# A change to a kernel

A Trainium2 kernel in raw Bass. Each change is traced through the code before it is run; then its result is given, and at the end why.

## The inputs

From the reference program:

~~~python
D_MODEL = 1024
BATCH = 1
SEQ = 256
DEPTH = 2
DEC_BATCH = 8
DEC_SEQ = 16
PAST_LEN = 256
CHUNK = 64
N_HEADS = 16
HEAD_DIM = D_MODEL // N_HEADS
D_FF = 2816
CONV_K = 31
N_A = DEPTH // 2
N_B = DEPTH - N_A
N_SUB = 3
ALPHA = float((2 * DEPTH) ** 0.25)
BETA = float((8 * DEPTH) ** -0.25)
Q_BLOCK = 128
LN_EPS = 1e-5
kernel_name = 'yoco_conformer_fox_stream_step'
_drawn_inputs = setup_inputs
def setup_inputs(seed: int = 0) -> dict:
    key = jax.random.key(seed)
    ks = jax.random.split(key, 40)
    n = lambda i, shape, s: jax.random.normal(ks[i], shape, jnp.float32) * s
    D = D_MODEL
    return {
        'x_prompt': n(0, (BATCH, SEQ, D), 1.0),
        'x_sample': n(1, (DEC_BATCH, DEC_SEQ, D), 1.0),
        'cache_conv': n(2, (N_A, DEC_BATCH, CONV_K - 1, D), 0.5),
        'cache_k': n(3, (DEC_BATCH, PAST_LEN, N_HEADS, HEAD_DIM), 1.0),
        'cache_v': n(4, (DEC_BATCH, PAST_LEN, N_HEADS, HEAD_DIM), BETA),
        'cache_logf': jax.nn.log_sigmoid(3.0 + n(5, (DEC_BATCH, PAST_LEN, N_HEADS), 1.0)),
        'c_prompt': n(6, (BATCH, D), 1.0),
        'c_sample': n(7, (DEC_BATCH, D), 1.0),
        'w_ada': n(8, (DEPTH, D, N_SUB * 3 * D), 0.1 * D ** -0.5),
        'b_ada': n(9, (DEPTH, N_SUB * 3 * D), 0.01),
        'ln_g': 1.0 + n(10, (DEPTH, N_SUB, D), 0.01),
        'ln_b': n(11, (DEPTH, N_SUB, D), 0.01),
        'ffn_w_gate': n(12, (DEPTH, 2, D, D_FF), D ** -0.5),
        'ffn_w_up': n(13, (DEPTH, 2, D, D_FF), D ** -0.5),
        'ffn_w_down': n(14, (DEPTH, 2, D_FF, D), BETA * D_FF ** -0.5),
        'pw1_w': n(15, (N_A, D, 2 * D), D ** -0.5),
        'pw1_b': n(16, (N_A, 2 * D), 0.01),
        'dw_w': n(17, (N_A, CONV_K, D), CONV_K ** -0.5),
        'dw_b': n(18, (N_A, D), 0.01),
        'conv_ln_g': 1.0 + n(19, (N_A, D), 0.01),
        'conv_ln_b': n(20, (N_A, D), 0.01),
        'pw2_w': n(21, (N_A, D, D), BETA * D ** -0.5),
        'pw2_b': n(22, (N_A, D), 0.01),
        'w_ada_kv': n(23, (D, 2 * D), 0.1 * D ** -0.5),
        'b_ada_kv': n(24, (2 * D,), 0.01),
        'w_k': n(25, (D, D), D ** -0.5),
        'w_v': n(26, (D, D), BETA * D ** -0.5),
        'w_f': n(27, (D, N_HEADS), D ** -0.5),
        'b_f': jnp.linspace(1.0, 6.0, N_HEADS, dtype=jnp.float32) + n(28, (N_HEADS,), 0.01),
        'w_q': n(29, (N_B, D, D), D ** -0.5),
        'w_o': n(30, (N_B, D, D), BETA * D ** -0.5),
    }
def setup_inputs(seed=0):
    import zlib
    import numpy as np
    out = dict(_drawn_inputs(seed))
    spreads = {}
    factors = {'cache_logf': 8.0,
     'b_ada': 3.721,
     'pw1_b': 5.351,
     'dw_b': 8.0,
     'conv_ln_g': 8.0,
     'conv_ln_b': 8.0,
     'pw2_b': 7.823,
     'b_ada_kv': 3.964}
    for name, (base, spread) in spreads.items():
        noise = np.random.default_rng([zlib.crc32(name.encode()), seed]).standard_normal(out[name].shape)
        drawn = base * np.exp(spread * noise) if base else spread * noise
        out[name] = __import__('jax').numpy.asarray(drawn.astype(out[name].dtype))
    for name, factor in factors.items():
        out[name] = (out[name] * factor).astype(out[name].dtype)
    return out
~~~

## The kernel

This version passes the check below. Parts that the changes do not touch are left out, as marked.

~~~python
from contextlib import ExitStack
import numpy as np
import concourse.bass as bass
from concourse import mybir
F32 = mybir.dt.float32
F32R = mybir.dt.float32r
ALU = mybir.AluOpType
ACT = mybir.ActivationFunctionType
AX = mybir.AxisListType
P = 128
D = 1024
KT = D // P
SEQ = 256
DB, DS = 8, 16
T = SEQ + DB * DS
FF = 2816
FT = FF // P
PAST = 256
# ... lines 19 to 25 stand in the diff
ALPHA = float(4 ** 0.25)
EPS = 1e-5
UNIT = 1024
RING = 4
DOWN_K = ((0, 8), (8, 7), (15, 7))
FFN_UNITS = 2 * FT + 3 * KT
NK = PAST + DS
NEG = -1e30
U_FFN0 = 0
U_PW1 = U_FFN0 + FFN_UNITS
U_PW2 = U_PW1 + 2 * KT
U_FFN1 = U_PW2 + KT
U_K = U_FFN1 + FFN_UNITS
U_V = U_K + KT
U_FFN2 = U_V + KT
U_Q = U_FFN2 + FFN_UNITS
# ... lines 42 to 65 left out
def build_program(nc, W, ADA, par_d, con_d, x_d, c_d, conv_d, kt_d, v_d, lf_d, wf_d,
                  y_o, kT_o, v_o, lf_o, conv_o, ncp_d, ncs_d):
    with ExitStack() as ctx:
# ... lines 69 to 71 left out
        def sb(name, shape, dt=F32):
            n = int(np.prod(shape[1:])) * 4
# ... lines 74 to 80 left out
        hH = sb("hH", [P, KT, T], F32R)
# ... lines 82 to 89 left out
        BLK = KT * T * 4
# ... lines 91 to 97 left out
        diag = at("diag", [P, 2, TAPS_PE, P], hid + 3 * BLK)
        pacc = at("pacc", [P, 2, T], hid + 3 * BLK + 8192)
        assert 8 * TAPS_PE * P <= 8192
# ... lines 101 to 103 left out
        kv32 = at("kv32", [P, KT, T], hid + 2 * BLK)
        kF = at("kF", [P, KT, T], hid + 3 * BLK)
        vS = at("vS", [P, 3, D], hid + 4 * BLK)
        hH_off = hH.manual_sbuf_range[0]
# ... lines 108 to 144 left out
        rstd = sb("rstd", [P, T])
# ... lines 146 to 163 left out
        par_in, wf_in, con_in, x_in, c_in, convc_in, lf_in, conv_out = (sem(n) for n in (
            "par_in", "wf_in", "con_in", "x_in", "c_in", "convc_in", "lf_in", "conv_out"))
# ... lines 166 to 174 left out
        zs_done, mean_ok, zc_done, sq_done, sp_done, var_ok, sd_done, rs_done, zn_done = (sem(n) for n in (
            "zs_done", "mean_ok", "zc_done", "sq_done", "sp_done", "var_ok", "sd_done", "rs_done", "zn_done"))
        ab_done, hp_done, hs1_done, hs_done, hh_done, hl_done, xa_done = (sem(n) for n in (
            "ab_done", "hp_done", "hs1_done", "hs_done", "hh_done", "hl_done", "xa_done"))
# ... lines 179 to 182 left out
        prod = [sem(f"prod{i}") for i in range(4)]
        hidh = [sem(f"hidh{i}") for i in range(4)]
        hidl = [sem(f"hidl{i}") for i in range(4)]
        hist_ok, sig_done, u_done, tapP, tapS, convst_ok = (sem(n) for n in (
            "hist_ok", "sig_done", "u_done", "tapP", "tapS", "convst_ok"))
# ... lines 188 to 190 left out
        kf_done, vs_done, f_mm, lf_chain, lfe_done, lfg_done, ncum_done, lfo_done = (sem(n) for n in (
            "kf_done", "vs_done", "f_mm", "lf_chain", "lfe_done", "lfg_done", "ncum_done", "lfo_done"))
        kv_out, nc_out, fin_out = sem("kv_out"), sem("nc_out"), sem("fin_out")
# ... lines 194 to 203 left out
        M_S0, M_S1, M_PW2, M_S2, M_KV, M_S3, M_S4, M_O, M_S5 = range(9)
        FFN_M = [M_S0, M_S2, M_S3, M_S5]
        FFN_U = [U_FFN0, U_FFN1, U_FFN2, U_FFN3]
        FFN_LN = [0, 3, 4, 6]
# ... lines 208 to 223 left out
        def over_tokens(ap, k):
            return ap.unsqueeze(3).to_broadcast([P, k, DB, DS])
        block = ctx.enter_context(nc.Block())
        @block.sync
        def _(sp):
# ... lines 229 to 239 left out
            def ffn(fi):
                u, (c, na, nd) = FFN_U[fi], FFN_ADA[fi]
                if fi != 2:
                    w_units(u, RING, wait=fi > 0)
# ... lines 244 to 250 left out
                    with sp.Fori(0, 2) as i:
                        for dd in range(4):
                            ada_chunk(c + na + 4 * i + dd)
                            for j in range(3):
                                w_unit(u + 48 + 12 * i + 3 * dd + j, (3 * dd + j) % RING)
                else:
                    with sp.Fori(0, 5) as i:
                        w_units(u + 48 + RING * i, RING)
            sp.dma_start(craw[:], c_d).then_inc(c_in, 16)
            sp.dma_start(par[:], par_d).then_inc(par_in, 16)
            sp.dma_start(con[:], con_d).then_inc(con_in, 16)
            for c in range(FIRST_CHUNKS):
                sp.dma_start(land[:, c, 0], ADA[2 * c]).then_inc(land_in[c], 16)
                sp.dma_start(land[:, c, 1], ADA[2 * c + 1]).then_inc(land_in[c], 16)
# ... lines 265 to 271 stand in the diff
                ada_chunk(CH_S1 + 2 * i + 1)
                w_units(U_PW1 + RING + RING * i, RING)
            w_units(U_PW2 + RING, RING)
            sp.wait_ge(convst_ok, 1)
            sp.dma_start(conv_o, conv_st[:]).then_inc(conv_out, 16)
            ffn(1)
            sp.dma_start(lfS[:, :, 0:PAST], lf_d).then_inc(lf_in, 16)
            w_units(U_K + RING, RING)
            sp.wait_ge(ncum_done, NG)
            sp.dma_start(ncs_d, lfS[:]).then_inc(nc_out, 16)
            sp.dma_start(ncp_d, lfP[:]).then_inc(nc_out, 16)
            sp.dma_start(lf_o, lf_n[:]).then_inc(nc_out, 16)
            w_units(U_V, 3 * RING)
            sp.wait_ge(kf_done, KT)
            sp.dma_start(kT_o, kF[:]).then_inc(kv_out, 16)
            sp.wait_ge(vs_done, 6)
# ... lines 288 to 291 left out
            sp.wait_ge(nc_out, 48)
            sp.wait_ge(hl_done, 4 * M_S4 + 4)
            sp.wait_ge(xa_done, 5 * KT)
# ... lines 295 to 349 left out
        def _(pool):
# ... lines 351 to 361 left out
            def modulate(mi):
                n, _, _, kv = MODS[mi]
                dst = kv32 if mi in (3, 4) else h32
                pool.wait_ge(ab_done, mi + 1)
                for q in range(4):
                    ks = slice(2 * q, 2 * q + 2)
                    if n >= 0:
                        pool.wait_ge(zn_done, 4 * n + q + 1)
                    else:
                        pool.wait_ge(x_in, 16)
                    dd = streams(dst[:, ks, SEQ:T])
                    g.tensor_tensor(dd, streams(z[:, ks, SEQ:T]),
                                    over_tokens(Am[:, mi % 2, ks, 1:NG], 2), ALU.mult).then_inc(hs1_done, 1)
                    pool.wait_ge(hs1_done, 4 * mi + q + 1)
                    g.tensor_tensor(dd, dd, over_tokens(Bm[:, mi % 2, ks, 1:NG], 2), ALU.add)\
                        .then_inc(hs_done, 1)
            def residual(e):
                for k in range(KT):
                    c = e * KT + k
                    g.tensor_scalar(xa[:, k, :], z[:, k, :], gA[:, c:c + 1], bA[:, c:c + 1],
                                    ALU.mult, ALU.add).then_inc(xa_done, 1)
            modulate(0)
# ... lines 384 to 396 stand in the diff
                pool.wait_ge(z_ready, 2 + KT + d - 1)
                g0 = TAPS_POOL * d
                pool.wait_ge(prod_done, g0 + 2)
                s0 = TAPS_POOL * j
                g.tensor_tensor(pacc[:, j], tprod[:, s0 % PRODS], tprod[:, (s0 + 1) % PRODS], ALU.add)\
                    .then_inc(pacc_done, 2)
                for t in range(2, TAPS_POOL):
                    pool.wait_ge(prod_done, g0 + t + 1)
                    pool.wait_ge(pacc_done, PRODS + g0 + t)
                    g.tensor_tensor(pacc[:, j], pacc[:, j], tprod[:, (s0 + t) % PRODS], ALU.add)\
                        .then_inc(pacc_done, 1)
            def add_tile(d):
                pool.wait_ge(z_ready, 2 + KT + d + 1)
# ... lines 410 to 424 left out
            modulate(2)
            residual(2)
            sums(3)
            modulate(3)
            pool.wait_ge(f_mm, 1)
            pool.wait_ge(hl_done, 4 * M_KV + 4)
            modulate(4)
            residual(3)
            sums(4)
            modulate(5)
            residual(4)
            def pair_q(pr, s):
                for hh in range(2):
                    rows = slice(HD * hh, HD * hh + HD)
                    g.tensor_copy(qP[rows, s, hh, :], q32[rows, pr, 0:SEQ]).then_inc(qp_done, 1)
                    pool.wait_ge(qp_done, 2 * pr + hh + 1)
            def block_q(b, s):
                g.tensor_copy(knS[:, s], Kn[:, :, bass.ds(DS * b, DS)]).then_inc(qbd_done, 1)
                pool.wait_ge(qbd_done, 3 * b + 1)
                for hh in range(2):
                    rows = slice(HD * hh, HD * hh + HD)
# ... lines 446 to 466 left out
            modulate(6)
            residual(5)
            sums(6)
        @block.scalar
        def _(act):
            a = nc.scalar
            def refill(n, slot, wait_used=True):
                if wait_used:
                    act.wait_ge(w_used, n - (RING - 1))
                act.wait_ge(w_in[slot], landed(n, slot))
                a.activation(wH[:, slot, :], raw[:, slot, :], ACT.Copy).then_inc(w_hi, 1)
            def landed(n, slot):
                return 4 * n - 4 * slot + 16
            def ada_evac(c, bank=ADB):
                act.wait_ge(a_mm, c + 1)
                a.activation(adaS[:], bank[:, 0:256], ACT.Copy).then_inc(a_ev, 1)
            def ada_mods(c, bank=ADB):
                act.wait_ge(a_tr, c + 1)
                for j in range(2):
# ... lines 486 to 492 stand in the diff
                    a.activation(sq[:, 2 * q:2 * q + 2, :], z[:, 2 * q:2 * q + 2, :], ACT.Square)\
# ... lines 494 to 499 stand in the diff
                for q in range(4):
                    if mi is not None:
                        if mi == 0:
                            act.wait_ge(x_in, 16)
                        elif mi != 4:
                            act.wait_ge(zn_done, 4 * MODS[mi][0] + q + 1)
                        if mi != 4:
                            for k in (2 * q, 2 * q + 1):
                                op = a.activation(src[:, k, 0:SEQ], z[:, k, 0:SEQ], ACT.Identity,
                                                  bias=Bm[:, mi % 2, k, 0:1], scale=Am[:, mi % 2, k, 0:1])
                            op.then_inc(hp_done, 1)
                        act.wait_ge(hp_done, 4 * mi + q + 1)
                        act.wait_ge(hs_done, 4 * mi + q + 1)
                    a.activation(dst[:, 2 * q:2 * q + 2, :], src[:, 2 * q:2 * q + 2, :], ACT.Copy)\
                        .then_inc(hh_done, 1)
            def ffn(fi):
                u, (c, na, nd) = FFN_U[fi], FFN_ADA[fi]
                def gate_up(i, with_ada):
                    for j in range(2):
                        f, n = 2 * i + j, u + 4 * i + 2 * j
                        act.wait_ge(w_used, n + 1)
                        act.wait_ge(prod[fi], f + 1)
                        a.activation(sg[:, j, :], bank[2 * j][:, 0:T], ACT.Silu).then_inc(sg_done[fi], 1)
                        refill(n + RING, 2 * j)
                        refill(n + RING + 1, 2 * j + 1)
                        act.wait_ge(prod[fi], f + 3)
                        a.activation(hidH[:, f, :], tmp[:, j, :], ACT.Copy).then_inc(hidh[fi], 1)
# ... lines 527 to 531 left out
                with act.Fori(0, na) as i:
                    gate_up(i, True)
                if na < 11:
                    with act.Fori(na, 11) as i:
                        gate_up(i, False)
                if nd:
                    with act.Fori(0, 2) as i:
                        for dd in range(4):
                            for j in range(3):
                                refill(u + 48 + 12 * i + 3 * dd + j, (3 * dd + j) % RING)
                                if j == 0:
                                    ada_evac(c + na + 4 * i + dd)
                            ada_mods(c + na + 4 * i + dd)
                else:
# ... lines 546 to 552 stand in the diff
            act.wait_ge(con_in, 16)
# ... lines 554 to 562 stand in the diff
            with act.Fori(0, 4) as i:
                for j in range(2):
                    d, n = 2 * i + j, U_PW1 + 4 * i + 2 * j
                    act.wait_ge(cv_mm, d + 1)
                    for t in range(TAPS_PE):
                        op = a.activation(diag[:, j, t, :], ident, ACT.Identity, scale=pcol("dw_w", CK * d + t))
                    op.then_inc(diag_done, 1)
                    ada_evac(CH_S1 + d)
                    act.wait_ge(w_used, n + 2)
                    act.wait_ge(u_done, d + 1)
                    a.activation(sg[:, j, :], bank[2 * j + 1][:, 0:T], ACT.Sigmoid,
                                 bias=pcol("pw1_b", KT + d)).then_inc(sig_done, 1)
                    refill(n + RING, 2 * j)
                    refill(n + RING + 1, 2 * j + 1)
                    act.wait_ge(u_done, 2 + d + 1)
                    for t in range(TAPS_POOL):
                        k, slot = TAPS_PE + t, (TAPS_POOL * j + t) % PRODS
                        act.wait_ge(pacc_done, TAPS_POOL * d + t + 1)
                        w = pcol("dw_w", CK * d + k)
                        a.activation(tprod[:, slot, 0:SEQ], uP[:, d, k:k + SEQ], ACT.Identity, scale=w)
                        a.activation(tprod[:, slot, SEQ:T].rearrange("p (b t) -> p b t", b=DB),
# ... lines 584 to 590 stand in the diff
                    a.activation(h32[:, k, :], z[:, k, :], ACT.Silu, bias=pcol("cln_b", k),
                                 scale=pcol("cln_g", k)).then_inc(silu_done, 1)
                act.wait_ge(silu_done, 2 * q + 2)
                a.activation(hH[:, 2 * q:2 * q + 2, :], h32[:, 2 * q:2 * q + 2, :], ACT.Copy).then_inc(hh_done, 1)
# ... lines 595 to 601 stand in the diff
            split_h(M_KV, 3, kv32, kvH)
            act.wait_ge(lf_chain, 1)
            a.activation(lf_e[:], lf_e[:], ACT.Exp, scale=-1.0).then_inc(lfe_done, 1)
            act.wait_ge(lfe_done, 1)
            a.activation(lf_g[:], lf_e[:], ACT.Ln, bias=1.0).then_inc(lfg_done, 1)
            with act.Fori(0, 2) as i:
                for j in range(RING):
                    n = U_K + RING * i + j
# ... lines 610 to 615 stand in the diff
                    refill(n + RING, j)
# ... lines 617 to 624 stand in the diff
            act.wait_ge(xa_done, 5 * KT)
            with act.Fori(0, 2) as i:
                for j in range(RING):
                    n = U_Q + RING * i + j
                    act.wait_ge(w_used, n + 1)
                    a.activation(q32[:, RING * i + j, :], bank[j][:, 0:T], ACT.Copy, scale=HD ** -0.5)\
                        .then_inc(q_done, 1)
                    refill(n + RING, j)
            def soft(kind, i, j):
                J, slot = job(kind, i, j), j % 4
                act.wait_ge(nm_done, J + 1)
                if not isinstance(J, int) or J >= 4:
                    act.wait_ge(t_mm, J - 3)
                parts = 2 if kind == "p" else 1
# ... lines 639 to 654 left out
                    if with_ada and j == 2:
                        ada_evac(CH_S4 + i)
                    if with_ada and j == 3:
                        ada_mods(CH_S4 + i)
            act.wait_ge(q_done, KT)
            body("p", 0, True)
            with act.Fori(1, 4) as i:
                body("p", i, True)
            body("s", 0)
            with act.Fori(1, 4) as i:
                body("s", i)
            body("s", 4, scores=False)
            act.wait_ge(o_done, JP + JS)
            split_h(M_O, None, z, hH)
# ... lines 669 to 675 stand in the diff
                c = 6 * KT + k
                act.wait_ge(zn_done, 4 * 6 + k // 2 + 1)
                op = a.activation(z[:, k, :], z[:, k, :], ACT.Identity, bias=pcol("ln_b", c), scale=pcol("ln_g", c))
                if k % 2:
                    op.then_inc(y_done, 1)
        @block.vector
        def _(dve):
            v = nc.vector
            small = [0]
            def step(op):
                small[0] += 1
                op.then_inc(sm_done, 1)
                dve.wait_ge(sm_done, small[0])
            def refill(n, slot):
                dve.wait_ge(w_hi, n + 1)
                v.tensor_tensor(wL[:, slot, :], raw[:, slot, :], wH[:, slot, :].bitcast(F32), ALU.subtract)\
                    .then_inc(w_lo, 1)
            def normalise(n, meanwhile, h=None):
                dve.wait_ge(mean_ok, n + 1)
                for q in range(4):
                    ks = slice(2 * q, 2 * q + 2)
                    v.tensor_tensor(z[:, ks, :], z[:, ks, :],
                                    MEAN[:, 0:T].unsqueeze(1).to_broadcast([P, 2, T]), ALU.subtract)\
                        .then_inc(zc_done, 1)
                for q in range(4):
                    dve.wait_ge(sq_done, 4 * n + q + 1)
                    v.tensor_tensor(sq[:, 2 * q, :], sq[:, 2 * q, :], sq[:, 2 * q + 1, :], ALU.add)\
                        .then_inc(sp_done, 1)
                for mi in meanwhile:
                    prepare(mi)
# ... lines 706 to 718 stand in the diff
                shift, scale = mods[:, KT * vec:KT * vec + KT, :], mods[:, KT * vec + KT:KT * vec + 2 * KT, :]
                gg = pcol("ln_g", e * KT, KT).unsqueeze(2).to_broadcast([P, KT, NG])
                bb = pcol("ln_b", e * KT, KT).unsqueeze(2).to_broadcast([P, KT, NG])
                step(v.scalar_tensor_tensor(Am[:, mi % 2], scale, 1.0, gg, ALU.add, ALU.mult))
                step(v.scalar_tensor_tensor(Bm[:, mi % 2], scale, 1.0, bb, ALU.add, ALU.mult))
                v.tensor_tensor(Bm[:, mi % 2], Bm[:, mi % 2], shift, ALU.add).then_inc(ab_done, 1)
            def modulate(mi):
                dve.wait_ge(ab_done, mi + 1)
                for k in range(KT):
                    op = v.tensor_scalar(kv32[:, k, 0:SEQ], z[:, k, 0:SEQ], Am[:, mi % 2, k, 0:1],
                                         Bm[:, mi % 2, k, 0:1], ALU.mult, ALU.add)
                    if k % 2:
                        op.then_inc(hp_done, 1)
            def rest(m, src, hi, lo, q):
                ks = slice(2 * q, 2 * q + 2)
                dve.wait_ge(hh_done, 4 * m + q + 1)
                v.tensor_tensor(lo[:, ks, :], src[:, ks, :], hi[:, ks, :].bitcast(F32), ALU.subtract)\
                    .then_inc(hl_done, 1)
            def rest_h(m, src, hi, lo):
                for q in range(4):
                    rest(m, src, hi, lo, q)
            def gate(r):
                vec = GATE_VEC[r]
                dve.wait_ge(a_mod, 4 * (vec + 1))
                v.tensor_scalar(Gm[:, r % 2], mods[:, KT * vec:KT * vec + KT, :], 1.0,
                                1.0 if r in (1, 4) else 0.5, ALU.add, ALU.mult).then_inc(gm_done, 1)
                dve.wait_ge(gm_done, r + 1)
            def add_residual(r, d, src, par2, bias=None):
                G = Gm[:, r % 2]
                if bias is None:
                    v.scalar_tensor_tensor(z[:, d, 0:SEQ], src[:, 0:SEQ], G[:, d, 0:1], xa[:, d, 0:SEQ],
                                           ALU.mult, ALU.add)
                    v.tensor_tensor(epS[:, par2].rearrange("p (b t) -> p b t", b=DB),
                                    src[:, SEQ:T].rearrange("p (b t) -> p b t", b=DB),
                                    G[:, d, 1:NG].unsqueeze(2).to_broadcast([P, DB, DS]), ALU.mult)\
                        .then_inc(ep1_done, 1)
                else:
                    v.tensor_scalar(z[:, d, 0:SEQ], src[:, 0:SEQ], bias, G[:, d, 0:1], ALU.add, ALU.mult)
                    v.scalar_tensor_tensor(epS[:, par2].rearrange("p (b t) -> p b t", b=DB),
                                           src[:, SEQ:T].rearrange("p (b t) -> p b t", b=DB), bias,
                                           G[:, d, 1:NG].unsqueeze(2).to_broadcast([P, DB, DS]),
                                           ALU.add, ALU.mult).then_inc(ep1_done, 1)
                dve.wait_ge(ep1_done, KT * r + d + 1)
                if bias is not None:
                    v.tensor_tensor(z[:, d, 0:SEQ], z[:, d, 0:SEQ], xa[:, d, 0:SEQ], ALU.add)
                v.tensor_tensor(z[:, d, SEQ:T], epS[:, par2], xa[:, d, SEQ:T], ALU.add).then_inc(z_ready, 1)
# ... lines 765 to 771 stand in the diff
                        dve.wait_ge(w_used, n + 2)
                        dve.wait_ge(sg_done[fi], f + 1)
                        v.tensor_tensor(tmp[:, j, :], sg[:, j, :], bank[2 * j + 1][:, 0:T], ALU.mult)\
                            .then_inc(prod[fi], 1)
                        refill(n + RING, 2 * j)
                        refill(n + RING + 1, 2 * j + 1)
                        dve.wait_ge(hidh[fi], f + 1)
                        v.tensor_tensor(hidL[:, f, :], tmp[:, j, :], hidH[:, f, :].bitcast(F32), ALU.subtract)\
                            .then_inc(hidl[fi], 1)
                gate(r)
                dve.wait_ge(xa_done, KT * (r + 1))
                def down(i, dd, n_refill):
                    n = u + 2 * FT + 12 * i + 3 * dd
                    dve.wait_ge(w_used, n + 3)
                    add_residual(r, 4 * i + dd, bank[4 + dd % 2], dd % 2)
                last = fi == 3
                if not last:
                    with dve.Fori(0, 2) as i:
                        for dd in range(4):
                            for j in range(3):
                                refill(u + 48 + 12 * i + 3 * dd + j, (3 * dd + j) % RING)
                            down(i, dd, 3)
                else:
                    for i in range(2):
                        for dd in range(4):
                            for j in range(3):
                                if 12 * i + 3 * dd + j < 20:
                                    refill(u + 48 + 12 * i + 3 * dd + j, (3 * dd + j) % RING)
                            down(i, dd, 3)
                normalise(n_ln, PREP[r], NEXT_H[r])
            PREP = {0: [1], 2: [3, 4], 3: [5], 5: []}
# ... lines 803 to 817 stand in the diff
            dve.sem_inc(pacc_done, PRODS)
            def join(d, j):
                dve.wait_ge(cv_mm, 2 + d + 1)
                dve.wait_ge(tapP, TAPS_DVE * (d + 1))
                dve.wait_ge(tapS, TAPS_DVE * (d + 1))
                v.tensor_tensor(z[:, d, :], z[:, d, :], bank[4 + j][:, 0:T], ALU.add).then_inc(fin1_done, 1)
                dve.wait_ge(pacc_done, PRODS + TAPS_POOL * (d + 1))
                dve.wait_ge(fin1_done, d + 1)
                v.tensor_tensor(z[:, d, :], z[:, d, :], pacc[:, j], ALU.add).then_inc(z_ready, 1)
            def conv_body(i):
                for j in range(2):
                    d, n = 2 * i + j, U_PW1 + 4 * i + 2 * j
                    dve.wait_ge(sig_done, d + 1)
                    A = bank[2 * j]
                    v.scalar_tensor_tensor(uP[:, d, HIST:], A[:, 0:SEQ], pcol("pw1_b", d), sg[:, j, 0:SEQ],
                                           ALU.add, ALU.mult)
                    v.scalar_tensor_tensor(uS[:, d, :, HIST:], A[:, SEQ:T].rearrange("p (b t) -> p b t", b=DB),
                                           pcol("pw1_b", d), sg[:, j, SEQ:T].rearrange("p (b t) -> p b t", b=DB),
                                           ALU.add, ALU.mult).then_inc(u_done, 1)
                    refill(n + RING, 2 * j)
                    refill(n + RING + 1, 2 * j + 1)
                    dve.wait_ge(u_done, 2 + d + 1)
                    zP = z[:, d, 0:SEQ]
                    zS = z[:, d, SEQ:T].rearrange("p (b t) -> p b t", b=DB)
                    for t in range(TAPS_DVE):
                        k = TAPS_PE + TAPS_POOL + t
                        w = pcol("dw_w", CK * d + k)
                        sP, sS = uP[:, d, k:k + SEQ], uS[:, d, :, k:k + DS]
                        if t == 0:
                            v.tensor_scalar(zP, sP, w, pcol("dw_b", d), ALU.mult, ALU.add).then_inc(tapP, 1)
                            v.tensor_scalar(zS, sS, w, pcol("dw_b", d), ALU.mult, ALU.add).then_inc(tapS, 1)
                        else:
                            dve.wait_ge(tapP, TAPS_DVE * d + t)
                            v.scalar_tensor_tensor(zP, sP, w, zP, ALU.mult, ALU.add).then_inc(tapP, 1)
                            dve.wait_ge(tapS, TAPS_DVE * d + t)
                            v.scalar_tensor_tensor(zS, sS, w, zS, ALU.mult, ALU.add).then_inc(tapS, 1)
                    if not isinstance(d, int) or d > 0:
                        join(d - 1, 1 - j)
            conv_body(0)
# ... lines 857 to 859 left out
            normalise(1, [], (M_PW2, h32, hH, hL))
            gate(1)
            dve.wait_ge(xa_done, 2 * KT)
            with dve.Fori(0, 2) as i:
                for j in range(RING):
                    n = U_PW2 + RING * i + j
                    refill(n + RING, j)
                    dve.wait_ge(w_used, n + 1)
                    add_residual(1, RING * i + j, bank[j], j % 2, bias=pcol("pw2_b", RING * i + j))
            normalise(2, [2], (M_S2, h32, hH, hL))
            ffn(1)
            dve.wait_ge(f_mm, 1)
            step(v.tensor_scalar(lf_l[:], bank[6][0:H, 0:T], par[0:H, PAR["b_f"][0]:PAR["b_f"][0] + 1], None,
                                 ALU.add))
            step(v.tensor_scalar(lf_m[:], lf_l[:], 0.0, None, ALU.min))
            v.scalar_tensor_tensor(lf_e[:], lf_m[:], -2.0, lf_l[:], ALU.mult, ALU.add).then_inc(lf_chain, 1)
            dve.wait_ge(lfg_done, 1)
            step(v.tensor_tensor(lf_n[:], lf_m[:], lf_g[:], ALU.subtract))
            dve.wait_ge(lf_in, 16)
            step(v.tensor_copy(lfS[:, :, PAST:NK], lf_n[:, SEQ:T].rearrange("h (b t) -> h b t", b=DB)))
            one_row = pcol("ln_g", 0)[0:H, :]
            for b in range(DB):
                v.tensor_tensor_scan(lfS[:, b, :], one_row.to_broadcast([H, NK]), lfS[:, b, :], 0.0,
                                     ALU.mult, ALU.subtract).then_inc(ncum_done, 1)
# ... lines 884 to 892 stand in the diff
            def row_max(kind, i, j):
                slot, w = j % 4, width(kind, j)
                dve.wait_ge(s_mm, job(kind, i, j) + 1)
                if kind == "p":
                    v.tensor_reduce(nmx[:, slot, :], bank[slot][:, 0:2 * w].rearrange("p (h w) -> p h w", h=2),
                                    AX.X, ALU.max, negate=True).then_inc(nm_done, 1)
                else:
                    v.tensor_reduce(nmx[:, slot, 0:1], bank[slot][:, 0:w], AX.X, ALU.max, negate=True)\
                        .then_inc(nm_done, 1)
            def norm(kind, i, j):
                J, slot, w = job(kind, i, j), j % 4, width(kind, j)
                n = 2 if kind == "p" else 1
                dve.wait_ge(p_done, J + 1)
                v.reciprocal(rin[:, slot, 0:n], rsm[:, slot, 0:n]).then_inc(ri_done, 1)
                dve.wait_ge(ri_done, J + 1)
                if kind == "p":
                    pr = prS[:, slot, 0:2 * w].rearrange("p (h w) -> p h w", h=2)
                    v.tensor_tensor(pr, pr, rin[:, slot, :].unsqueeze(2).to_broadcast([P, 2, w]), ALU.mult)\
                        .then_inc(pn_done, 1)
                else:
                    v.tensor_scalar(prS[:, slot, 0:w], prS[:, slot, 0:w], rin[:, slot, 0:1], None, ALU.mult)\
# ... lines 914 to 920 left out
            def out_stream(i, j):
                dve.wait_ge(o_mm, 4 * i + j + 1)
                for hh in range(2):
                    rows = slice(HD * hh, HD * hh + HD)
# ... lines 925 to 939 left out
            dve.wait_ge(xa_done, 5 * KT)
# ... lines 941 to 947 left out
            rest_h(M_O, z, hH, hL)
            gate(4)
            with dve.Fori(0, 2) as i:
                for j in range(RING):
                    n = U_O + RING * i + j
                    refill(n + RING, j)
                    dve.wait_ge(w_used, n + 1)
                    add_residual(4, RING * i + j, bank[j], j % 2)
            normalise(5, [6], (M_S5, h32, hH, hL))
            ffn(3)
        @block.tensor
        def _(pe):
# ... lines 960 to 962 left out
            def unit(n, slot, out, movH, movL, k0=0, nk=8, start=True, stop=True, ready=None):
                pe.wait_ge(w_lo, n + 1)
                for k in range(nk):
                    if ready is not None and k % 2 == 0:
# ... lines 967 to 971 left out
            def ada_mm(c, tile, waits, bank=ADB, read=None):
                read = c if read is None else read
# ... lines 974 to 992 left out
            def stats(n):
# ... lines 994 to 996 left out
                mm(MEAN[:, 0:T], ones, z[:, KT - 1, :], start=False, stop=True).then_inc(mean_ok, 1)
# ... lines 998 to 1001 left out
            def ffn(fi):
                u, (c, na, nd) = FFN_U[fi], FFN_ADA[fi]
                m = FFN_M[fi]
                def gate_up(i, with_ada):
                    for j in range(2):
                        f, n = 2 * i + j, u + 4 * i + 2 * j
                        pe.wait_ge(prod[fi], f + 1)
                        unit(n, 2 * j, bank[2 * j][:, 0:T], hH, hL, ready=m)
                        unit(n + 1, 2 * j + 1, bank[2 * j + 1][:, 0:T], hH, hL)
# ... lines 1011 to 1020 left out
                with pe.Fori(0, 2) as i:
                    for dd in range(4):
                        pe.wait_ge(z_ready, KT * FFN_LN[fi] + 4 * i + dd + 1)
                        for j, (k0, nk) in enumerate(DOWN_K):
                            n = u + 2 * FT + 12 * i + 3 * dd + j
                            pe.wait_ge(hidl[fi], k0 + nk)
# ... lines 1027 to 1032 left out
                stats(FFN_LN[fi])
# ... lines 1034 to 1041 left out
            def taps(d, j):
# ... lines 1043 to 1045 left out
                for t in range(TAPS_PE):
                    first, last = t == 0, t == TAPS_PE - 1
                    mm(bank[4 + j][:, 0:SEQ], diag[:, j, t, :], uP[:, d, t:t + SEQ], start=first, stop=last)
                for t in range(TAPS_PE):
                    first, last = t == 0, t == TAPS_PE - 1
# ... lines 1051 to 1053 left out
            def conv_body(i):
                for j in range(2):
                    d, n = 2 * i + j, U_PW1 + 4 * i + 2 * j
                    pe.wait_ge(u_done, d + 1)
                    unit(n, 2 * j, bank[2 * j][:, 0:T], hH, hL, ready=M_S1)
                    ada_mm(CH_S1 + d, araw, ring_waits(CH_S1 + d))
                    unit(n + 1, 2 * j + 1, bank[2 * j + 1][:, 0:T], hH, hL)
# ... lines 1061 to 1069 left out
            with pe.Fori(0, 2) as i:
                for j in range(RING):
                    pe.wait_ge(z_ready, 2 + KT * 2 - 4 + 4 * i + j + 1)
                    unit(U_PW2 + RING * i + j, j, bank[j][:, 0:T], hH, hL, ready=M_PW2)
# ... lines 1074 to 1076 left out
            for k in range(KT):
                if k % 2 == 0:
                    pe.wait_ge(hl_done, 4 * M_KV + k // 2 + 1)
                op = mm(bank[6][0:H, 0:T], wf[:, k, :], kv32[:, k, :], start=k == 0, stop=k == KT - 1)
            op.then_inc(f_mm, 1)
            for i in range(2):
                for j in range(RING):
                    if i:
                        pe.wait_ge(kf_done, j + 1)
                    unit(U_K + RING * i + j, j, bank[j][:, 0:T], kvH, kvL, ready=M_KV)
            for half in range(2):
                if half == 0:
                    pe.wait_ge(kf_done, KT)
                for j in range(RING):
                    n = U_V + RING * half + j
                    pe.wait_ge(w_lo, n + 1)
                    for t in range(3):
                        tok = slice(P * t, P * t + P)
                        for kk in range(2):
                            k = 2 * j + kk
                            for q, (h, w) in enumerate(((kvH, wH), (kvH, wL), (kvL, wH))):
                                op = mm(bank[3 * half + t][:, :], h[:, k, tok],
# ... lines 1099 to 1105 stand in the diff
                    if i:
                        pe.wait_ge(q_done, j + 1)
                    unit(U_Q + RING * i + j, j, bank[j][:, 0:T], hH, hL, ready=M_S4)
            pe.wait_ge(q_done, KT)
            def scores(kind, i, j):
                J, S, w = job(kind, i, j), bank[j % 4], width(kind, j)
                s = j // 2
                if kind == "p":
                    if j % 2 == 0:
                        pe.wait_ge(kp_in[s], 32 * i + 32)
                        pe.wait_ge(qp_done, 4 * i + 2 * s + 2)
                    mm(S[:, 0:2 * w], con[0:1, C_ONE:C_ONE + P], ncP[0:1, s, :, 0:w], start=True, stop=False)
                    qt = j % 2
                    for hh in range(2):
# ... lines 1120 to 1148 left out
            def values(kind, i, j):
# ... lines 1150 to 1157 left out
                if kind == "p":
# ... lines 1159 to 1161 left out
                    for hh in range(2):
                        rows = slice(HD * hh, HD * hh + HD)
# ... lines 1164 to 1167 left out
                else:
# ... lines 1169 to 1171 left out
                    for t in range(3):
                        rr = P if t < 2 else DS
                        for kk in range(4):
                            pair = slice(P * (4 * hf + kk), P * (4 * hf + kk) + P)
# ... lines 1176 to 1205 left out
            for i in range(2):
                for j in range(RING):
                    if i:
                        pe.wait_ge(z_ready, 2 + KT * 5 + j + 1)
                    unit(U_O + RING * i + j, j, bank[j][:, 0:T], hH, hL, ready=M_O)
# ... lines 1211 to 1217 left out
def _weight_stream(i):
# ... lines 1219 to 1233 left out
    square(U_K, i["w_k"])
    W[U_V:U_V + KT] = i["w_v"].reshape(4, 2, P, 2, 512).transpose(3, 0, 2, 1, 4).reshape(KT, P, UNIT)
    ffn(U_FFN2, 1, 0)
# ... lines 1237 to 1305 left out
~~~

## The check

Each version is built for the chip and then run in the instruction-level simulator with its race detector on. The run must end, and the outputs must be finite and agree with the reference within bounds. A version can fail by a data race, a semaphore race, a deadlock, NaN or inf, wrong values, a read of memory that it has not written, or a refusal by the build. The simulator fills memory that was never written with NaN and refuses most reads of bytes that still belong to an earlier tile.

## Change 1, to the kernel above

~~~diff
--- before.py
+++ after.py
@@ -19,7 +19,7 @@
 H, HD = 16, 64
 CK = 31
 HIST = CK - 1
-TAPS_PE, TAPS_POOL = 7, 10
+TAPS_PE, TAPS_POOL = 8, 8
 TAPS_DVE = CK - TAPS_PE - TAPS_POOL
 PRODS = 4
 NG = 1 + DB
@@ -265,7 +265,7 @@
             sp.dma_start(z[:], x_d).then_inc(x_in, 16)
             ffn(0)
             sp.dma_start(wf[:], wf_d).then_inc(wf_in, 16)
-            sp.wait_ge(xa_done, 2 * KT)
+            sp.wait_ge(mean_ok, 1)
             sp.dma_start(conv_in[:], conv_d).then_inc(convc_in, 16)
             with sp.Fori(0, 4) as i:
                 ada_chunk(CH_S1 + 2 * i)
@@ -384,13 +384,13 @@
             pool.wait_ge(init_dve, 1)
             residual(0)
             sums(0)
-            modulate(1)
-            residual(1)
+            pool.wait_ge(convc_in, 16)
             g.memset(uP[:, :, 0:HIST], 0.0).then_inc(hist_ok, 1)
-            pool.wait_ge(convc_in, 16)
             for k in range(KT):
                 op = g.tensor_copy(uS[:, k, :, 0:HIST], conv_in[:, k])
             op.then_inc(hist_ok, 1)
+            modulate(1)
+            residual(1)
             g.memset(zs[:], 0.0).then_inc(zs_clear, 1)
             pool.wait_ge(zs_clear, 1)
             def add_products(d, j):
@@ -486,7 +486,7 @@
                     op = a.activation(mods[:, 2 * c + j, :], bank[:, 256 + 16 * j:256 + 16 * j + NG], ACT.Identity,
                                       bias=pcol("b_ada", 2 * c + j))
                 op.then_inc(a_mod, 1)
-            def squares(n):
+            def squares(n, following=None):
                 a.preload_act_table(ACT.Sqrt)
                 for q in range(4):
                     act.wait_ge(zc_done, 4 * n + q + 1)
@@ -494,6 +494,8 @@
                         .then_inc(sq_done, 1)
                 act.wait_ge(var_ok, n + 1)
                 a.activation(sd[:], VAR[:, 0:T], ACT.Sqrt, bias=eps[:, 0:1]).then_inc(sd_done, 1)
+                if following is not None:
+                    a.preload_act_table(following)
             def split_h(m, mi, src, dst):
                 if mi is not None:
                     act.wait_ge(ab_done, mi + 1)
@@ -546,7 +548,7 @@
                     with act.Fori(0, 5) as i:
                         for j in range(RING):
                             refill(u + 48 + RING * i + j, j)
-                squares(FFN_LN[fi])
+                squares(FFN_LN[fi], (ACT.Sigmoid, None, None, None)[fi])
             act.wait_ge(c_in, 16)
             a.activation(cact[:], craw[:], ACT.Silu).then_inc(cact_ok, 1)
             act.wait_ge(par_in, 16)
@@ -554,9 +556,11 @@
             for c in range(FIRST_CHUNKS):
                 ada_evac(c, (ADB, MEAN)[c % 2])
                 ada_mods(c, (ADB, MEAN)[c % 2])
-            for n in range(RING):
+            for n in range(2):
                 refill(n, n, wait_used=False)
             split_h(M_S0, 0, h32, hH)
+            for n in range(2, RING):
+                refill(n, n, wait_used=False)
             ffn(0)
             split_h(M_S1, 1, h32, hH)
             act.wait_ge(hl_done, 4 * M_S1 + 4)
@@ -584,7 +588,7 @@
                                      uS[:, d, :, k:k + DS], ACT.Identity, scale=w).then_inc(prod_done, 1)
                         if t == PRODS:
                             ada_mods(CH_S1 + d)
-            squares(1)
+            squares(1, ACT.Silu)
             for q in range(4):
                 act.wait_ge(zn_done, 4 * 1 + q + 1)
                 for k in (2 * q, 2 * q + 1):
@@ -595,7 +599,7 @@
             with act.Fori(0, 2) as i:
                 for j in range(RING):
                     refill(U_PW2 + RING + RING * i + j, j)
-            squares(2)
+            squares(2, ACT.Silu)
             split_h(M_S2, 2, h32, hH)
             act.wait_ge(conv_out, 16)
             ffn(1)
@@ -610,6 +614,8 @@
                     act.wait_ge(w_used, n + 1)
                     a.activation(kF[:, RING * i + j, :], bank[j][:, 0:T], ACT.Copy).then_inc(kf_done, 1)
                     refill(n + RING, j)
+            act.wait_ge(nc_out, 48)
+            split_h(M_S3, 4, kv32, hH)
             for half in range(2):
                 for j in range(RING):
                     n = U_V + RING * half + j
@@ -617,8 +623,6 @@
                 for t in range(3):
                     a.activation(vS[:, t, half * 512:(half + 1) * 512], bank[3 * half + t][:, :], ACT.Copy)\
                         .then_inc(vs_done, 1)
-            act.wait_ge(nc_out, 48)
-            split_h(M_S3, 4, kv32, hH)
             act.wait_ge(kv_out, 32)
             ffn(2)
             split_h(M_S4, 5, h32, hH)
@@ -669,7 +673,7 @@
             with act.Fori(0, 2) as i:
                 for j in range(RING):
                     refill(U_O + RING + RING * i + j, j)
-            squares(5)
+            squares(5, ACT.Silu)
             split_h(M_S5, 6, h32, hH)
             ffn(3)
             for k in range(KT):
@@ -706,13 +710,12 @@
                 dve.wait_ge(sd_done, n + 1)
                 v.reciprocal(rstd[:], sd[:]).then_inc(rs_done, 1)
                 dve.wait_ge(rs_done, n + 1)
-                for q in range(4 + 1):
-                    if q < 4:
-                        ks = slice(2 * q, 2 * q + 2)
-                        v.tensor_tensor(z[:, ks, :], z[:, ks, :],
-                                        rstd[:].unsqueeze(1).to_broadcast([P, 2, T]), ALU.mult).then_inc(zn_done, 1)
-                    if h and q >= 1:
-                        rest(*h, q - 1)
+                for q in range(4):
+                    ks = slice(2 * q, 2 * q + 2)
+                    v.tensor_tensor(z[:, ks, :], z[:, ks, :],
+                                    rstd[:].unsqueeze(1).to_broadcast([P, 2, T]), ALU.mult).then_inc(zn_done, 1)
+                if h:
+                    rest_h(*h)
             def prepare(mi):
                 _, e, vec, _ = MODS[mi]
                 dve.wait_ge(a_mod, 4 * (vec + 2))
@@ -765,7 +768,6 @@
             def ffn(fi):
                 u, (c, na, nd) = FFN_U[fi], FFN_ADA[fi]
                 r, n_ln = FFN_SUB[fi], FFN_LN[fi]
-                dve.sem_inc(prod[fi], 2)
                 with dve.Fori(0, 11) as i:
                     for j in range(2):
                         f, n = 2 * i + j, u + 4 * i + 2 * j
@@ -803,15 +805,19 @@
             NEXT_H = {0: (M_S1, h32, hH, hL), 2: (M_KV, kv32, kvH, kvL), 3: (M_S4, h32, hH, hL), 5: None}
             dve.sem_inc(z_ready, 2)
             dve.sem_inc(u_done, 2)
+            for fi in range(4):
+                dve.sem_inc(prod[fi], 2)
             dve.wait_ge(par_in, 16)
             v.memset(eps[:], EPS)
             g0, b0 = PAR["ln_g"][0], PAR["ln_b"][0]
             v.tensor_scalar(gA[:], par[:, g0:g0 + 7 * KT], ALPHA, None, ALU.mult)
             v.tensor_scalar(bA[:], par[:, b0:b0 + 7 * KT], ALPHA, None, ALU.mult).then_inc(init_dve, 1)
-            for n in range(RING):
+            prepare(0)
+            for n in range(2):
                 refill(n, n)
-            prepare(0)
             rest_h(M_S0, h32, hH, hL)
+            for n in range(2, RING):
+                refill(n, n)
             ffn(0)
             dve.wait_ge(hist_ok, 2)
             dve.sem_inc(cv_mm, 2)
@@ -884,9 +890,11 @@
             v.tensor_tensor_scan(lfP[:], one_row.to_broadcast([H, SEQ]), lf_n[:, 0:SEQ], 0.0,
                                  ALU.mult, ALU.subtract).then_inc(ncum_done, 1)
             modulate(4)
-            for n in range(U_K + RING, U_FFN2 + RING):
+            for n in range(U_K + RING, U_V + RING):
                 refill(n, n % RING)
             rest_h(M_S3, kv32, hH, hL)
+            for n in range(U_V + RING, U_FFN2 + RING):
+                refill(n, n % RING)
             ffn(2)
             for n in range(U_Q + RING, U_O + RING):
                 refill(n, n % RING)
@@ -1099,7 +1107,7 @@
                                         w[:, j, 512 * kk:512 * kk + 512],
                                         start=k == 0 and q == 0, stop=k == KT - 1 and q == 2)
                     op.then_inc(w_used, 1)
-            pe.wait_ge(vs_done, 6)
+            pe.wait_ge(vs_done, 4)
             ffn(2)
             for i in range(2):
                 for j in range(RING):
~~~

### Trace

**1. Hunks in order.**
- `TAPS_PE, TAPS_POOL` go from 7, 10 to 8, 8. `TAPS_DVE` goes from 14 to 15. This touches `diag`, `pacc`, `tprod`, `tapP`, `tapS`, `prod_done`, `pacc_done`.
- SP: the `conv_in` load waits `mean_ok` 1 instead of `xa_done` 16.
- Pool: the history memset and copies move ahead of `modulate(1)`/`residual(1)`, with `convc_in` ahead of the memset.
- ACT: `squares` gains an optional table preload.
- ACT/DVE start: units 0 and 1 are split before the S0 activation split, 2 and 3 after. `prepare(0)` comes first on DVE.
- ACT/DVE: the M_S3 split moves ahead of the V units.
- `normalise`: all `zn_done` work precedes the `rest` calls.
- `prod[fi]` is credited with 2 for all four `fi` at start.
- PE: `vs_done` 6 becomes 4 before `ffn(2)`.

**2. Tap space.** `diag` is [128, 2, 8, 128] F32, or 2·8·128·4 = 8192 bytes per partition. `assert 8 * TAPS_PE * P <= 8192` holds with equality, and `pacc` starts at `+ 8192`. Nothing overlaps. ACT takes taps 8..15 and DVE 16..30, so with PE's 0..7 all 31 are covered once. The largest slice, `k:k + SEQ` at k = 30, ends at 286 = HIST + SEQ.

**3. Do the product slots still cycle?**
- ACT writes slot `(8j + t) % 4` after `pacc_done >= 8d + t + 1`. DVE credits 4, so the value is 4 plus products consumed.
- d = 0, t = 0..3: thresholds 1..4 are met by the credit. At t = 4 the threshold is 5. Pool's first add consumes products 0 and 1 and raises the value to 6, so slot 0 is free. At t = 7 the threshold is 8, needing four consumed, and slot 3 held product 3.
- d = 3 (j = 1), t = 0: threshold 25 needs 21 consumed, and slot 0 last held product 20.
- d = 7, t = 7: threshold 64 needs 60 consumed, and slot 3 last held product 59.
- Pool increments 2 + 6 = 8 per tile, matching `PRODS + TAPS_POOL * (d + 1)` in `join`.
- `if t == PRODS` still fires once, at t = 4 of 8.

The rotation closes.

**4. DVE and PE taps.** `tapP` gets 15 increments per tile. The wait `TAPS_DVE * d + t` and the `join` wait `TAPS_DVE * (d + 1)` use the same constant. The eight PE taps open at t = 0 and stop at t = 7 in `bank[4 + j]`. `diag` parity is guarded by `cv_mm >= d + 1` over a credit of 2, so tile d-2 is finished. Both parities close.

**5. Can the earlier `conv_in` and history writes hit live FFN0 data?**
- The offsets of `conv_in`, `uP` and `uS` are left out; `diag` and `pacc` lie in the `hid` area.
- `mean_ok` 1 comes from the final mean matmul of `stats(0)`, which follows every down matmul on PE. The Trainium skill's tensor engine page states that matmuls start and complete in program order. Hence all reads of `hidH`/`hidL` by PE are over at `mean_ok` 1. DVE's read of `hidH` is before `hidl`, which PE waited on.
- Pool has no `mean_ok` wait of its own, but `pool.wait_ge(convc_in, 16)` now stands before the memset. That DMA is issued only after `mean_ok`, so the memset is ordered too.
- What the old wait also covered is normalisation: `sq`, `sd`, `rstd`. If `conv_in` shared bytes with `sq`, the new wait would be short. The line placing `sq` is not shown, so this remains an unseen risk, not a finding.
- The copies into `uS` follow `convc_in`, and `hist_ok` still reaches 2 before DVE's `cv_mm` credit.

**6. Could that reordering deadlock?** Pool waits `convc_in`; SP waits `mean_ok`; PE needs `sums(0)`, which Pool has already issued. DVE's `rest_h` for M_S1 needs Pool's `modulate(1)`, which comes after the copies and depends on nothing DVE does after `prepare(1)`. `hist_ok` 2 is awaited by DVE only after `ffn(0)`. No cycle.

**7. Start sequence.** ACT posts `w_hi` 1, 2, then runs `split_h(M_S0, ...)`. That needs `ab_done` 1 and Pool's `hs_done`. DVE runs `prepare(0)` first, and its `a_mod` wait is fed by ACT's earlier first chunks. DVE then makes `w_lo` 1, 2, the four `rest` pieces, and `w_lo` 3, 4. PE's units 0 and 1 need `w_lo` 2 and `hl_done` 4; unit 2 needs `w_lo` 3. No piece of `rest_h` waits for units 2 or 3, so this runs through. The `step` counts remain sequential.

**8. Early `prod` credit: does PE lose its bank guard?**
- For f = 0 and 1, `pe.wait_ge(prod[fi], f + 1)` is met from the start.
- The next line is `unit(n, 2 * j, bank[2 * j][:, 0:T], hH, hL, ready=m)`, which waits `hl_done`.
- ffn(1): M_S2's `hl_done` follows DVE's `add_residual(1, ...)` reads of banks 0..3. ffn(3): M_S5's follows `add_residual(4, ...)` likewise. DVE is strict FIFO by the skill's PSUM page.
- ffn(2): M_S3's `hl_done` no longer follows V, so `vs_done` must guard.
- ACT's first Silu waits `w_used n + 1`, so its overwrite of `sg` is behind the same chain.
- All `prod[fi]` increments stay on DVE with the credit first. Waits 1 and 2 can be met only by the credit, so a semaphore race does not arise.

**9. Is `vs_done` 4 enough?** V half 0 uses banks 0, 1, 2 and half 1 uses 3, 4, 5, copied in that order. Value 4 means banks 0..3 are copied. FFN2 gate/up writes banks 0..3. Banks 4 and 5 appear in the down phase, behind `pe.wait_ge(hidl[fi], k0 + nk)`, at least 8. Each `hidl` follows a `hidh` that ACT issues after all six V copies and `kv_out` 32. Banks 4 and 5 are therefore read before being overwritten. `ADB` is used beside the taps in banks 4 and 5, and beside gate/up, so it is a bank apart from these.

**10. M_S3 before V.**
- ACT has refilled U_K+4..U_V+3, and DVE completes exactly those before `rest_h(M_S3, ...)`. PE's V half 0 needs only U_V..U_V+3, so it is free to run.
- ACT's `nc_out` 48 comes from SP DMAs issued after `ncum_done` and before `w_units(U_V, 3 * RING)`. DVE made `ncum_done` before `modulate(4)`, so the wait is met.
- The split then needs DVE's `modulate(4)` and Pool's, both before their dependent waits.
- After that ACT and DVE both take U_V+4..U_FFN2+3 in the same order. `hH` is overwritten only after `nc_out`, as the wait moved with the split, and `hL` only after `hh_done`. V reads `kvH`/`kvL`, not `hH`. No cycle and no overwrite.

**11. `normalise` and preload.** `rest` reads `src` after `hh_done`, which ACT posts after `zn_done`; posting all four `zn_done` first cannot block. `preload_act_table(following)` has no tensor operand and runs after the Sqrt. A preloaded set changes only which load comes early.

**12. Weighing.** No printed line yields a fault. The riskiest new access is the `conv_in` DMA with the history memset that follows it, closed for FFN data by `sp.wait_ge(mean_ok, 1)` together with `pool.wait_ge(convc_in, 16)`; the residue is an unseen alias with `sq`. Next is PE's early entry into `ffn(2)`, closed by `vs_done` 4 and the `hidl` wait. The forecast is a pass.

Verdict before the run: it passes the check (chance of passing: 80 in 100).

### Result

The version failed with a data race.

~~~text
RaceCondition: Single-core race (core 0)
WRITE(z_50) without proper synchronization with prior op READ(z_50) which is Pool instruction #47, but this WRITE is only synchronized with Pool instructions through #46.
Prior Instruction I-1485 :  PL TensorScalarPtr out=[dt.float32@xa_49_set:[[3072, 128], [1, 384]]] in=[dt.float32@z_50_set:[[3072, 128], [1, 384]], dt.float32@gA_101_set+8:[[56, 128], [1, 1]], dt.float32@bA_102_set+8:[[56, 128], [1, 1]]] op0=AluOpType.mult reverse0=False op1=AluOpType.add reverse1=False apply_transpose=False is_tensor_scalar_addr=False is_scalar_tensor_tensor=False is_tensor_tensor_scan=False negate_second_output=False  update:S[xa_done]++1
Current Instruction I-5338 : DVE TensorScalarPtr wait:S[u_done]>=3 out=[dt.float32@z_50_set:[[3072, 128], [1, 256]]] in=[dt.float32@uP_62_set+16:[[2288, 128], [1, 256]], dt.float32@par_92_set+336:[[569, 128], [1, 1]], dt.float32@par_92_set+312:[[569, 128], [1, 1]]] op0=AluOpType.mult reverse0=False op1=AluOpType.add reverse1=False apply_transpose=False is_tensor_scalar_addr=False is_scalar_tensor_tensor=False is_tensor_tensor_scan=False negate_second_output=False  update:S[tapP]++1
~~~

## Trying a fix

The message names Pool #47, the k = 0 read of `z` in `residual(1)` (`gA` offset 8 is KT), and DVE's first tap at d = 0, which writes `z[:, 0, 0:SEQ]`. DVE is ordered only through Pool #46. Before the change, the history memset and copies followed `modulate(1)` and `residual(1)`, so `dve.wait_ge(hist_ok, 2)` also covered those reads. The change posts both `hist_ok` increments ahead of `residual(1)`; the tap's own `u_done` wait says nothing of Pool. DVE must learn that all eight `residual(1)` reads are done: `xa_done` at 2 * KT, eight per residual. Waiting beside `hist_ok`, before the `cv_mm` and `pacc_done` credits, covers every tile and restores the order that ACT took through those credits. The later `xa_done` wait before PW2 is after the tap writes.

~~~diff
--- before.py
+++ after.py
@@ -821,4 +821,5 @@
             ffn(0)
             dve.wait_ge(hist_ok, 2)
+            dve.wait_ge(xa_done, 2 * KT)
             dve.sem_inc(cv_mm, 2)
             dve.sem_inc(pacc_done, PRODS)
~~~

All eight reads now precede any tap write, while the history work keeps its earlier place. No deadlock arises: `residual(1)` needs `modulate(1)`, whose `ab_done` and `zn_done` DVE posts inside `ffn(0)`. The next `xa_done` increments come from `residual(2)`, ordered after the sixteen counted. No space or count changes. The risk left is a second fault behind the stop, likely in the moved M_S3 split or the `vs_done` wait. Chance of passing: 84 in 100.

The patched version passed the check.

The run confirms that the wait closes the race; the patched version was not run on a chip. It is more order than needed: tile 0 needs only its own k = 0 read, `xa_done` 9. The overlap of the other seven reads with DVE's first convolution work is given up. The same wait just ahead of the first tap would also order the eight reads before the tap writes; that form was not run.

## Why change 1 failed

The deciding rule is the detector's: a write needs synchronization with another engine's earlier read of the same bytes. The Trainium skill's architecture page agrees, since engines are independent unless a semaphore joins them. Before the change Pool's order protected the read, because the history work came after it and DVE waited for that work. A chip could compute `xa` from partial convolution sums in place of the normalised `z`; how often was not measured.

The trace in hindsight. Step 6's conclusion that there is no cycle holds, but one of its reasons is false: `modulate(1)` does depend on work that DVE does after `prepare(1)`, because it waits for `zn_done`, which `normalise` posts after that call. Those increments come before `rest_h` in DVE's order, so no deadlock follows. The step is also too narrow. It followed `modulate(1)` past the copies only to test for deadlock and stopped at "No cycle". Step 5 likewise closed with "`hist_ok` still reaches 2 before DVE's `cv_mm` credit", which is true but ignores which Pool work that count used to follow. It also listed normalisation as what the old SP wait covered and passed over the `residual(1)` reads that `xa_done` counts.

No step visited `g.tensor_scalar(xa[:, k, :], z[:, k, :], ...)` against `zP = z[:, d, 0:SEQ]`. Listing the waits between `ffn(0)` and the first `zP` write in the failing version shows `hist_ok`, `sig_done`, `w_hi` (inside `refill`) and `u_done`, none of which follows the `residual(1)` reads there.

Step 9's remark that `ADB` "is a bank apart" is an inference from its use, as the line that defines `ADB` is not printed. The product-slot counts of step 3 recount correctly. Step 12's "No printed line yields a fault" is false: the `residual(1)` read, the moved `hist_ok` increments and the `zP` write are all printed.

To carry over. When a change moves a semaphore increment earlier on its engine, list the instructions it no longer follows. Check each buffer they read against the later writes, and each buffer they write against the later reads and writes, of every engine that is ordered by that semaphore, directly or through another engine; in PSUM, check by bank and quadrant, and another engine's later reads against their reads too.
